# A change to a kernel

A Trainium2 kernel in raw Bass. Each change is traced through the code before it is run; then its result is given, and at the end why.

## The inputs

From the reference program:

~~~python
D_MODEL = 1024
BATCH = 1
SEQ = 512
DEPTH = 1
CTX_LEN = 256
GRID_W = 64
EXPAND = 2
D_INNER = EXPAND * D_MODEL
D_FOURIER = D_INNER // 4
FOURIER_GROUP = 64
N_FOURIER_GROUPS = D_FOURIER // FOURIER_GROUP
D_SSD = D_INNER - D_FOURIER
SSD_HEAD_DIM = 64
N_SSD_HEADS = D_SSD // SSD_HEAD_DIM
N_BC_GROUPS = 4
HEADS_PER_GROUP = N_SSD_HEADS // N_BC_GROUPS
D_STATE = 128
CONV_K = 3
CONV_CH = D_SSD + 2 * N_BC_GROUPS * D_STATE
CHUNK = 128
D_PROJ = 2 * D_FOURIER + D_SSD + CONV_CH + 2 * N_SSD_HEADS
PROJ_SPLITS = (D_FOURIER, 2 * D_FOURIER, 2 * D_FOURIER + D_SSD, 2 * D_FOURIER + D_SSD + CONV_CH)
EPS = 1e-6
DEPTH_2 = 2
HEAD_DIM = 64
HG_HEADS = 4
HG_WIDTH = HG_HEADS * HEAD_DIM
HG_CHUNK = 64
ATT_HEADS = 8
ATT_KV_HEADS = 2
ATT_WIDTH = ATT_HEADS * HEAD_DIM
ATT_KV_WIDTH = ATT_KV_HEADS * HEAD_DIM
WINDOW = 128
ROPE_THETA = 10000.0
SG_GROUPS = 4
SG_WIDTH = SG_GROUPS * HEAD_DIM
SG_CHUNK = 128
MIX_WIDTH = HG_WIDTH + ATT_WIDTH + SG_WIDTH
D_FF = 2816
N_NORMS = 8
def setup_inputs(seed=0):
    out = dict(first_inputs(seed))
    for name, value in second_inputs(seed + 1).items():
        if name != "x":
            out[name + "_2"] = value
    return out
def setup_inputs(seed=0):
    import zlib
    import numpy as np
    out = dict(_drawn_inputs(seed))
    spreads = {}
    factors = {'ctx': 8.0,
     'c_ctx': 8.0,
     'conv_b': 4.689,
     'd_skip': 4.04,
     'ssd_norm_w': 2.971,
     'b_fourier': 24.215,
     'attn_sinks_2': 8.0,
     'sg_ln_gain_2': 3.16,
     'hgrn_norm_gain_2': 3.584}
    for name, (base, spread) in spreads.items():
        noise = np.random.default_rng([zlib.crc32(name.encode()), seed]).standard_normal(out[name].shape)
        drawn = base * np.exp(spread * noise) if base else spread * noise
        out[name] = __import__('jax').numpy.asarray(drawn.astype(out[name].dtype))
    for name, factor in factors.items():
        out[name] = (out[name] * factor).astype(out[name].dtype)
    return out
~~~

## The kernel

This version passes the check below. Parts that the changes do not touch are left out, as marked.

~~~python
from contextlib import ExitStack
import numpy as np
import concourse.bass as bass
from concourse import mybir
F32 = mybir.dt.float32
F32R = mybir.dt.float32r
I32 = mybir.dt.int32
U8 = mybir.dt.uint8
ALU = mybir.AluOpType
ACT = mybir.ActivationFunctionType
AX = mybir.AxisListType
P = 128
# ... lines 13 to 25 left out
RING_STAGES = ("gu", "down", "out2", "gate", "proj")
UNIT = 8
DEPTH = 2
# ... lines 29 to 57 left out
for _layer in range(DEPTH):
    STREAM += [(("gu", _layer, 0), 2 * FT, KT), (("down", _layer, 0), KT, FT),
               (("in2", _layer), IN_T, KT), (("out2", _layer), KT, KT),
               (("gu", _layer, 1), 2 * FT, KT), (("down", _layer, 1), KT, FT),
               (("gate", _layer), KT, KT), (("proj", _layer), KT, PLE_T)]
WHOLE_UNITS = ADA_T * KT // UNIT
# ... lines 64 to 67 left out
def stream_plan(stages):
# ... lines 69 to 73 left out
    units = -(-block // UNIT)
    return first, tile, -(-units // SLOTS) * SLOTS
def accumulators(stages):
    bank, earlier, last, ring = [], [], {}, 0
    for name, n, _ in stages:
        if name[0] == "out2":
            ring = 0
        for m in range(n):
# ... lines 82 to 85 left out
            elif name[0] == "in2" and m == LEADS:
                bank.append(5)
            elif name == "out1":
# ... lines 89 to 103 left out
    def done(self, name, *keys, bank_of=None):
        s = self.sem(name)
        self.n[name] += 1
        for key in keys:
            assert (name, key) not in self.values, (name, key)
            self.values[name, key] = self.n[name]
        if bank_of is not None:
            self.freed[bank_of] = (name, self.n[name])
        return s, 1
    def after(self, name, key):
        if self.counted is None:
            return self.sem(name), 1
        return self.sem(name), self.counted[0][name, key]
# ... lines 117 to 128 left out
def fixed_tables():
# ... lines 130 to 144 left out
    for n, b in enumerate(LEVELS):
# ... lines 146 to 164 left out
def build(nc, a, out, counted, stages):
    first_block, first_tile, units = stream_plan(stages)
    acc_of, earlier = accumulators(stages)
    ctx = ExitStack()
    with ctx:
        ev = Events(nc, ctx, counted)
        done, after, bank_free = ev.done, ev.after, ev.bank_free
        base = -(-nc.sbuf_base // 32) * 32
        def at(name, offset, shape, dt=F32):
            return nc.alloc_sbuf_tensor_at(name, [P, *shape], dt, offset=base + offset)
        def loads(*names):
            return {n: ctx.enter_context(nc.semaphore(f"loaded_{n}")) for n in names}
        KB = 1024
        raw = at("raw", 0, [SLOTS, UNIT, P])
        whi = at("whi", 12 * KB, [SLOTS, UNIT, P], F32R)
        wlo = at("wlo", 24 * KB, [SLOTS, UNIT, P], F32R)
# ... lines 181 to 185 left out
        DYN = CONST + 15 * KB
# ... lines 187 to 193 left out
        par2 = at("par2", CONST + 6 * KB, [DEPTH, P2_COLS])
        lower = at("lower", CONST + 6 * KB + 640, [DEPTH, 2, 2])
# ... lines 196 to 207 left out
        MX = DYN + 39 * KB
        gate_b = at("gate_b", MX, [2, SEQ])
        key_k = at("key_k", MX + 4 * KB, [2, SEQ])
        diff = at("diff", MX + 8 * KB, [2, SEQ])
        q_dec = at("q_dec", MX + 12 * KB, [2, SEQ])
        k_dec = at("k_dec", MX + 16 * KB, [2, SEQ])
        hg_att = at("hg_att", MX + 20 * KB, [4, SEQ])
        k_tok = at("k_tok", MX + 28 * KB, [2, 4, P])
        v_tok = at("v_tok", MX + 32 * KB, [2, 4, P])
        state = at("state", MX + 36 * KB, [3, 2, P])
        tot = at("tot", MX + 48 * KB, [2, 4])
        e_tot = at("e_tot", MX + 48 * KB + 32, [2, 4])
# ... lines 220 to 230 stand in the diff
        ctx_raw = at("ctx_raw", DYN + 56 * KB, [KT, CTX])
        ctx_hi = at("ctx_hi", DYN + 40 * KB, [KT, CTX], F32R)
        ctx_lo = at("ctx_lo", DYN + 48 * KB, [KT, CTX], F32R)
        x_sq = at("x_sq", DYN, [KT, SEQ])
# ... lines 235 to 259 left out
        y_tok = [at(f"y_tok{g}", DYN + o * KB, [4, GC]) for g, o in enumerate((52, 58, 70, 24))]
# ... lines 261 to 280 left out
        ada_raw = [at(f"ada_raw{i}", o, [UNIT, P]) for i, o in
                   enumerate((36 * KB, 40 * KB, 44 * KB, DYN + 72 * KB, DYN + 76 * KB, DYN + 36 * KB, DYN + 88 * KB))]
        ada_hi = at("ada_hi", 48 * KB, [ADA_SPLIT, UNIT, P], F32R)
        ada_lo = at("ada_lo", 64 * KB, [ADA_SPLIT, UNIT, P], F32R)
# ... lines 285 to 288 left out
        join = at("join", DYN + 24 * KB + 192, [2])
        x_total = [inv_rms, sq_sum]
        ctx_total = at("ctx_total", DYN + 27 * KB, [CTX])
# ... lines 292 to 298 stand in the diff
        rot = table[:, C_ROT:C_ROT + P]
        banks = ctx.enter_context(nc.psum_tensor("banks", [P, 8, SEQ], F32))
        bank = [banks[:, i] for i in range(8)]
        acc = bank
        norm_bank = bank[4]
# ... lines 304 to 309 stand in the diff
        ctx_bank = [norm_bank, mix_bank[0]]
        raw_loaded = [ctx.enter_context(nc.semaphore(f"raw_loaded{i}")) for i in range(SLOTS)]
        ada_landed = [ctx.enter_context(nc.semaphore(f"ada_loaded{i}")) for i in range(ADA_SLOTS)]
        unit_split = ctx.enter_context(nc.semaphore("unit_split"))
        ld = loads("par1", "ctx", "dft_c", "dft_t", "x_again", "table", "masks", "par2", "pos", "h", *[f"mix{i}" for i in range(DEPTH)],
                   *[f"ple{i}" for i in range(DEPTH)])
# ... lines 316 to 324 left out
        def units_at(stage, m):
            return first_block[stage] // UNIT + m
# ... lines 327 to 344 left out
        def _(pool):
            unit_high = ev.sem("unit_high")
            split = [WHOLE_UNITS]
            def low_part(i):
                for s in (slice(n, n + 2) for n in range(0, UNIT, 2)):
# ... lines 350 to 357 left out
            def own_terms(g):
                pool.wait_ge(*after("cb_diag", ("x_own", g)))
                pool.tensor_tensor(y_tok[g][:, :, :].rearrange("p i (h f) -> p i h f", f=64),
                                   x_tok[:, :, g * GC:(g + 1) * GC].rearrange("p i (h f) -> p i h f", f=64),
                                   dt_tok[:, :, 6 * g:6 * g + 6].unsqueeze(3).broadcast_to([P, 4, 6, 64]), ALU.mult)\
# ... lines 363 to 375 left out
            for v in range(-6, HEADS):
                g, j = divmod(v + 6, 6)
                if g < GROUPS:
# ... lines 379 to 382 left out
                    elif j <= 4:
# ... lines 384 to 388 left out
            def low_rounds(upto):
                low_parts(min(upto, split[0] + (WHOLE_UNITS - split[0]) % SLOTS))
                begin, end = (split[0] - WHOLE_UNITS) // SLOTS, (upto - WHOLE_UNITS) // SLOTS
                if begin < end:
                    with pool.Fori(begin, end) as r:
                        for i in range(SLOTS):
                            pool.wait_ge(unit_high, r * SLOTS + (i + 1))
                            low_part(i).then_inc(unit_split, 1)
# ... lines 397 to 402 stand in the diff
        def mix1_hi(t):
            return xhi[:, t] if t < KT else mix_hi2[:, t - KT]
        def mix1_lo(t):
            return xlo[:, t] if t < KT else mix_lo2[:, t - KT]
        def units_to(q):
            layer, n = q
            return first_block[(("gu", layer, 0), ("in2", layer), ("gu", layer, 1), ("gate", layer))[n]] // UNIT
        @block.scalar
        def _(act):
# ... lines 412 to 421 left out
            def tile_ready(stage, m, k):
                used = (first_block[stage] + (m + 1) * k) // UNIT
# ... lines 424 to 437 left out
            def inverse_halves(key):
                for e in range(2):
                    dst = inv_rms[:, e * HALF:e * HALF + HALF]
                    act.wait_ge(*after("summed", (key, e)))
                    act.activation(dst, bank[4 + e][:, 0:HALF], ACT.Ln, scale=1.0 / D, bias=eps).then_inc(*done("log", (key, e)))
                    act.wait_ge(*after("log", (key, e)))
                    act.activation(inv_post[:, e], dst, ACT.Exp, scale=-0.5).then_inc(*done("inverse", (key, e)))
# ... lines 445 to 466 left out
            def inverse_root(*sums):
                for key, n, src, dst in sums:
                    act.wait_ge(*after("summed", key))
                    act.activation(dst, src, ACT.Ln, scale=1.0 / n, bias=eps).then_inc(*done("log", key))
                for key, n, src, dst in sums:
                    act.wait_ge(*after("log", key))
                    act.activation(dst, dst, ACT.Exp, scale=-0.5).then_inc(*done("inverse", key))
# ... lines 474 to 495 left out
            def hgrn_decays(layer, n):
# ... lines 497 to 499 left out
                act.activation(d[:, :, b:2 * b], d[:, :, b:2 * b], ACT.Exp)
                act.activation(d[:, :, 0:b], d[:, :, 0:b], ACT.Exp, scale=-1.0)\
                    .then_inc(*done("hg_exp", (layer, n)))
            def hgrn_chunk_decays(layer):
                act.wait_ge(*after("hg_diff", (layer, "end")))
                act.activation(diff[:, :, :], diff[:, :, :], ACT.Exp)
                act.activation(e_tot[:, :, :], tot[:, :, :], ACT.Exp)
                act.activation(gate_b[:, :, :], gate_b[:, :, :], ACT.Exp).then_inc(*done("hg_exp", (layer, "end")))
# ... lines 508 to 523 left out
            def attention_masks(layer):
                act.activation(ident_r[:], ident, ACT.Copy)
                act.activation(mask_r[:], table[:, C_AMASK:C_AMASK + 2 * P], ACT.Copy, scale=1.0 / SCALE)\
                    .then_inc(*done("att_exp", (layer, "mask")))
            def attention(layer):
                def value_tokens():
                    act.wait_ge(*after("att_vt", layer))
                    act.activation(va_tok[:, :, :], mix_bank[1][:].rearrange("p (n f) -> p n f", f=P), ACT.Copy)\
# ... lines 532 to 543 stand in the diff
                    k0 = 1 if i % 4 == 0 else 0
                    act.wait_ge(*after("att_turned", (layer, i)))
                    act.activation(probs_t[i % 2][:, :, k0:], turn_bank[i % 2][:].rearrange(
                        "p (e k f) -> p e k f", e=2, f=P)[:, :, k0:], ACT.Copy).then_inc(*done("att_pt", (layer, i)))
# ... lines 548 to 558 stand in the diff
                    elif i in (2, 3):
# ... lines 560 to 567 stand in the diff
                act.activation(z[:, 6:8], z[:, 6:8], ACT.Sigmoid).then_inc(*done("hg_act", ("hg_out_gate", layer)))
                log_and_exp()
            def gating_squares(layer):
                act.wait_ge(*after("sg_step", ("ln_x", layer)))
# ... lines 572 to 580 left out
            def first_block_act():
# ... lines 582 to 604 left out
                def modulated(k):
# ... lines 606 to 608 left out
                    act.activation(x_scaled[:, k], x_scaled[:, k], ACT.Identity, bias=mod[:, k, 0:1], scale=in_scale[:, k, 0:1])\
# ... lines 610 to 626 left out
                inverse_root(("ctx", D, mix_bank[0][:, 0:CTX], mix_bank[0][:, 0:CTX]))
# ... lines 628 to 647 left out
                for m in range(IN1A_T):
                    if m == 2:
                        rows_out(5)
                    elif m == 6:
# ... lines 652 to 656 left out
                    if m == DT0:
                        act.activation(dt_raw[:, 0:SEQ], acc[acc_of[t]][:], ACT.Identity, bias=par1[:, P1_DTB:P1_DTB + 1])\
                            .then_inc(*done("dt_raw", 0, bank_of=t))
                        act.activation(dt_raw[:, SEQ:], ctx_bank[0][:, 0:CTX], ACT.Identity,
                                       bias=par1[:, P1_DTB:P1_DTB + 1]).then_inc(*done("dt_raw", 1))
                    elif U0 <= m < ZF0:
                        act.activation(u_in[:, m - U0], acc[acc_of[t]][:], ACT.Copy).then_inc(*done("u", m - U0, bank_of=t))
                    elif m >= ZF0:
# ... lines 665 to 690 left out
                for n in range(2 * GROUPS):
                    g, d = divmod(n, 2)
                    if n == 6:
                        act.wait_ge(ld["masks"], 16 * (1 + 2 * (DT_ROWS // 16)))
                        act.activation(bias_rows[:, :, :], bias_pieces[:, :, :], ACT.Copy).then_inc(*done("dt_act", "bias"))
                    act.wait_ge(*after("state", n))
                    act.activation(h0[d][:, g * GC:(g + 1) * GC], bank[4 + n % 4][:, 0:GC], ACT.Copy).then_inc(*done("h0", n))
                for v in range(-6, HEADS):
# ... lines 699 to 720 left out
                    if v == 0:
                        act.wait_ge(*after("dt_step", ("dt_rows", 0)))
                        act.dma_start(pos[:].bitcast(I32), a["positions"].broadcast_to([P, SEQ])).then_inc(ld["pos"], 16)
# ... lines 724 to 752 left out
                for m in range(KT):
                    if m < OUT1_LEADS:
                        high_parts(first_block["out1"] // UNIT + OUT1_LEADS * MIX_T // UNIT + SLOTS - 1)
# ... lines 756 to 764 left out
            def conv_out(m):
# ... lines 766 to 768 left out
                if m >= C0:
                    act.activation(c_x[:, n], buf[:, 0:SEQ], ACT.Silu, bias=b).then_inc(*done("conv_out", m))
                elif m < XS0:
                    act.activation(b_x[:, n], buf[:, 0:SEQ], ACT.Silu, bias=b)
                    act.activation(buf[:, SEQ:], buf[:, SEQ:], ACT.Silu, bias=b).then_inc(*done("conv_out", m))
                else:
                    act.activation(buf[:, :], buf[:, :], ACT.Silu, bias=b).then_inc(*done("conv_out", m))
            def conv_tokens(m):
# ... lines 777 to 783 left out
                act.activation(tok[:, :, n * P:(n + 1) * P], mix_bank[1][:].rearrange("p (i f) -> p i f", f=P), ACT.Copy)
                dst = ctx_tokens[:, :, n * P:(n + 1) * P]
                act.activation(dst, mix_bank[2][:, 0:CTX].rearrange("p (i f) -> p i f", f=P), ACT.Copy)\
                    .then_inc(*done("conv_tok", m))
            def step_sizes_start():
# ... lines 789 to 791 left out
                act.activation(dt_small[:, 0:1], par1[:, P1_DTB + 1:P1_DTB + 2], ACT.Exp)
                act.activation(dt[1][:, :], dt[1][:, :], ACT.Exp, scale=-1.0).then_inc(*done("dt_act", "exp"))
            def step_sizes():
# ... lines 795 to 797 left out
                act.activation(dt[2][:, :], dt[2][:, :], ACT.Exp).then_inc(*done("dt_act", "weight"))
# ... lines 799 to 801 left out
                act.activation(dt_raw[:, 0:SEQ], cum[:, 0:SEQ], ACT.Exp).then_inc(*done("dt_act", "decay"))
# ... lines 803 to 848 left out
            def lower_bounds():
                act.wait_ge(*after("prepared", "logits"))
                act.activation(small[:, 8:12], small[:, 8:12], ACT.Exp).then_inc(*done("prepared_act", "logits"))
# ... lines 852 to 856 left out
            for layer in range(DEPTH):
                for s in range(4):
# ... lines 859 to 877 left out
                    elif s == 1:
# ... lines 879 to 907 left out
                        attention(layer)
                        y_out(("out2", layer), q, KT, y_dyn)
# ... lines 910 to 928 left out
        def _(v):
# ... lines 930 to 967 left out
            def mix_low(layer, t, src):
                v.wait_ge(*after("mix_high", (layer, t)))
                v.tensor_tensor(xlo[:, t], src, xhi[:, t].bitcast(F32), ALU.subtract)\
                    .then_inc(*done("mix_low", (layer, t)))
# ... lines 972 to 1000 left out
            def hgrn_diffs(layer, n):
# ... lines 1002 to 1004 left out
                v.tensor_tensor(dst, src, src[:, :, b - 1:b].broadcast_to([P, SEQ // b, 2 * b]), ALU.subtract)\
                    .then_inc(*done("hg_diff", (layer, n)))
            def hgrn_masked(layer, n):
# ... lines 1008 to 1012 left out
                m = masks[:, n].unsqueeze(1).broadcast_to([P, 4, P])
# ... lines 1014 to 1017 left out
            def hgrn_level(layer, n):
# ... lines 1019 to 1033 left out
                else:
                    v.tensor_tensor(diff[:, :, :].rearrange("p g (n f) -> p (g n) f", f=P),
                                    tot[:, :, :].rearrange("p g n -> p (g n)").unsqueeze(2).broadcast_to([P, 8, P]),
# ... lines 1037 to 1080 left out
                        .then_inc(*done("att_roped", ("att_rot_terms", (layer, i))))
                if 2 in parts:
                    v.wait_ge(*after("att_roped", ("att_rot_terms", (layer, i))))
                    v.tensor_tensor(zi, tmp[0][:], tmp[1][:], ALU.add).then_inc(*done("att_roped", (layer, i)))
# ... lines 1085 to 1096 stand in the diff
                        .then_inc(*done("att_shift", ("att_max2", (layer, i))))
# ... lines 1098 to 1116 stand in the diff
                        rotate(layer, 4, (i - 1,))
                    elif i in (4, 5, 7, 8):
                        hgrn_out(layer, i // 7, (i - 4) % 3)
                    elif i in (9, 11):
# ... lines 1121 to 1128 stand in the diff
                                       z[:, 10:12], ALU.mult, ALU.add).then_inc(*done("sg_step", ("ln_x", layer)))
            def gating_scale(layer):
                v.wait_ge(ld[f"mix{layer}"], 16)
                tri = table[:, C_TRI:C_TRI + P].unsqueeze(1).broadcast_to([P, 4, P])
# ... lines 1133 to 1138 left out
            def gating_out(layer):
                for g in range(2):
                    v.wait_ge(*after("sg_pe", ("sg_mixed", (layer, g))))
                    bias = mixpar[:, M2_SGB + g * P:M2_SGB + (g + 1) * P].unsqueeze(1).broadcast_to([P, 4, P])
                    v.tensor_tensor(z[:, 10 + g].rearrange("p (n f) -> p n f", f=P),
                                    acc[2 + g][:].rearrange("p (n f) -> p n f", f=P), bias, ALU.add)\
# ... lines 1145 to 1148 left out
            def prepare():
# ... lines 1150 to 1158 left out
                for l in range(DEPTH):
# ... lines 1160 to 1166 left out
                v.tensor_tensor(small[:, 8:12].rearrange("p (l g) -> p l g", l=2), small[:, 8:12].rearrange("p (l g) -> p l g", l=2),
                                small[:, 6:8].unsqueeze(1).broadcast_to([P, 2, 2]), ALU.mult).then_inc(*done("prepared", "probs"))
# ... lines 1169 to 1177 left out
                for l in range(DEPTH):
# ... lines 1179 to 1181 left out
            def prepare_angles():
# ... lines 1183 to 1194 left out
                for name, dst, turn in (("cos", cos_t, 0.25), ("sin", sin_t, 0.0)):
# ... lines 1196 to 1203 left out
                    for n, c in enumerate((c1, c2, c3)):
# ... lines 1205 to 1213 left out
            def first_block_dve():
# ... lines 1215 to 1223 left out
                def squares_added(key, dst, src):
                    v.wait_ge(*after("x_sq", key))
                    v.tensor_reduce(dst, src.rearrange("p k t -> p t k"), AX.X, ALU.add).then_inc(*done("x_added", key))
                def normed(key, dst, src, inverse):
                    n, t = src.shape[1:]
                    v.tensor_tensor(dst, src, inverse.unsqueeze(1).broadcast_to([P, n, t]), ALU.mult)\
                        .then_inc(*done("start_step", ("x_normed", key)))
                def modulation_half(e):
# ... lines 1232 to 1234 left out
                    v.tensor_tensor(mod[:, new], bank[TURNED][:, 2 * new.start:2 * new.stop].rearrange("p (m c) -> p m c", c=2),
                                    par1[:, P1_ADA + new.start:P1_ADA + new.stop].unsqueeze(2).broadcast_to([P, n, 2]), ALU.add)\
                        .then_inc(*done("start_step", ("mod", e)))
                    v.wait_ge(*after("start_step", ("mod", e)))
                    v.scalar_tensor_tensor(in_scale[:, k], mod[:, scales], 1.0,
                                           par1[:, P1_NORM + 4 * e:P1_NORM + 4 * e + 4].unsqueeze(2).broadcast_to([P, 4, 2]),
# ... lines 1241 to 1245 left out
                def in_low(k):
                    for c, (src, hi, lo) in enumerate(((x_scaled, xhi, xlo), (ctx_scaled, ctx_hi, ctx_lo))):
# ... lines 1248 to 1256 left out
                v.tensor_tensor(join[0:4], ident[0:4, 0:2], ident[0:4, 2:4], ALU.add).then_inc(*done("start_step", ("c_low", "join")))
# ... lines 1258 to 1265 left out
                normed("ctx", ctx_scaled[:, :, :], ctx_raw[:, :, :], mix_bank[0][:, 0:CTX])
# ... lines 1267 to 1285 left out
                for m in range(B0, U0):
                    if m == B0 + 5:
                        prepare()
                    if m == B0 + 2:
                        v.wait_ge(*after("mod_turned", "gate"))
                        v.tensor_tensor(mod[:, 2 * KT:], bank[6][:, 0:2 * KT].rearrange("p (m c) -> p m c", c=2),
                                        par1[:, P1_ADA + 2 * KT:P1_ADA + ADA_T].unsqueeze(2).broadcast_to([P, KT, 2]), ALU.add)\
# ... lines 1293 to 1304 left out
                for n in range(2 * GROUPS):
# ... lines 1306 to 1308 left out
                    v.tensor_tensor(ctx_weighted[n % 2][:, :, :].rearrange("p i (h f) -> p i h f", f=64),
                                    ctx_tok[:, :, g * GC:(g + 1) * GC].rearrange("p i (h f) -> p i h f", f=64),
                                    ctx_w_tok[:, :, d * HEADS + 6 * g:d * HEADS + 6 * g + 6].unsqueeze(3)
                                    .broadcast_to([P, 2, 6, 64]), ALU.mult).then_inc(*done("ctx_weighted", n))
# ... lines 1313 to 1317 left out
                v.wait_ge(*after("dt_act", "bias"))
# ... lines 1319 to 1451 left out
            def own_scale(g):
# ... lines 1453 to 1455 left out
                v.tensor_tensor(cbd, cbt[g % 2][:, :, :],
                                ident.unsqueeze(1).broadcast_to([P, 4, P]), ALU.mult).then_inc(*done("cb_diag", (g, 0)))
                v.wait_ge(*after("cb_diag", (g, 0)))
                v.tensor_reduce(dt_small[:, 0:4], cbd, AX.X, ALU.add).then_inc(*done("cb_diag", (g, 1)))
# ... lines 1460 to 1524 left out
            for layer in range(DEPTH):
                for s in range(4):
# ... lines 1527 to 1554 left out
                    elif s == 1:
# ... lines 1556 to 1582 left out
                        attention(layer)
# ... lines 1584 to 1611 left out
            boundary(before, y_dyn, "last", gains(DEPTH - 1, 7), None)
        @block.tensor
        def _(pe):
            def product(stage, tiles, k_tiles, hi, lo, source, key, after_first=None, leading=False, after_tile=None):
# ... lines 1616 to 1618 left out
                for ms, k in order:
                    x_h, x_l = (hi[:, k], lo[:, k]) if hi is not None else (mix1_hi(k), mix1_lo(k))
                    if leading and k == 0 and ms[0] == 0:
                        for e in range(2):
                            s = slice(e * HALF, e * HALF + HALF)
                            for m in ms:
                                t = first_tile[stage] + m
                                if e == 0 and earlier[t] is not None:
                                    pe.wait_ge(*(bank_free(earlier[t]) or (ev.sem("product"), 1)))
# ... lines 1628 to 1632 left out
                                pe.matmul(acc[acc_of[t]][:, s], whi[:, u % SLOTS, i], x_h[:, s], start=(e == 0), stop=False,
                                          skip_group_check=True)
                                pe.matmul(acc[acc_of[t]][:, s], wlo[:, u % SLOTS, i], x_h[:, s], start=False, stop=False,
                                          skip_group_check=True)
                    for m in ms if not (leading and k == 0 and ms[0] == 0) else []:
                        t = first_tile[stage] + m
                        if k == 0 and earlier[t] is not None:
                            pe.wait_ge(*(bank_free(earlier[t]) or (ev.sem("product"), 1)))
# ... lines 1641 to 1646 left out
                        pe.matmul(acc[acc_of[t]][:], whi[:, u % SLOTS, i], x_h, start=(k == 0), stop=False, skip_group_check=split)
                        pe.matmul(acc[acc_of[t]][:], wlo[:, u % SLOTS, i], x_h, start=False, stop=False, skip_group_check=split)
                    if leading and m < leads and k == k_tiles - 1:
                        after_first()
                    for m in ms:
# ... lines 1652 to 1655 left out
                        mm = pe.matmul(acc[acc_of[t]][:], whi[:, u % SLOTS, i], x_l, start=False, stop=(k == k_tiles - 1),
                                       skip_group_check=leading and m < leads)
                        keys = [("unit", u)] if i == UNIT - 1 else []
# ... lines 1659 to 1665 left out
            def place(stage, m, k, k_tiles, leads):
                b = first_block[stage] + (k * leads + m if m < leads else m * k_tiles + k)
                return b // UNIT, b % UNIT
            def sum_features(key, last, dst=None, srcs=None, lhs=None):
                srcs = srcs or [sq_sum[:]]
                pe.wait_ge(*last)
                for n, s in enumerate(srcs):
# ... lines 1673 to 1675 left out
            def sum_squares(key, name, q):
# ... lines 1677 to 1679 left out
                else:
# ... lines 1681 to 1683 left out
                    for e, s in enumerate(halves):
                        pe.matmul(bank[4 + e][:, 0:HALF], ones, sq_sum[:, s], start=True, stop=False)
                    if by_product:
                        pe.wait_ge(*after(name, (q, KT - 2)))
                        for e, s in enumerate(halves):
                            pe.matmul(bank[4 + e][:, 0:HALF], ones, tmp[1 + (KT - 2) % 2][:, s], start=False, stop=False)
                    for e, s in enumerate(halves):
# ... lines 1691 to 1693 left out
            def turn(dst, src):
                for n in range(4):
                    mm = pe.transpose(dst[:, n * P:(n + 1) * P], src[:, n * P:(n + 1) * P], ident)
# ... lines 1697 to 1712 left out
            def hgrn_step(layer, m):
# ... lines 1714 to 1716 left out
                elif m == 5 + levels:
# ... lines 1718 to 1723 left out
                elif m == 6 + levels:
# ... lines 1725 to 1732 left out
                elif m == 7 + levels:
                    for g in range(2):
# ... lines 1735 to 1737 left out
                        for n in range(4):
                            cs = slice(n * P, (n + 1) * P)
                            if n:
                                pe.matmul(bank[6 + g][:, cs], state[:, n - 1, g], q_dec[:, g, cs], start=True,
                                          stop=False, skip_group_check=True)
                            for e in range(2):
                                s = slice(64 * e, 64 * e + 64)
                                mm = pe.matmul(bank[6 + g][s, cs], v_tok[:, g, n, s], hg_att[:, 2 * g + e, cs],
                                               start=(n == 0), stop=True, skip_group_check=True)
                        mm.then_inc(*done("hg_o", (layer, g)))
                elif m == 8 + levels:
# ... lines 1749 to 1751 left out
            def rotated(layer, i):
# ... lines 1753 to 1756 left out
                elif i == 3:
                    pe.wait_ge(*after("hg_act", ("hg_o_copied", (layer, 1))))
                elif i == 4:
                    pe.wait_ge(*after("att_vtok", layer))
                pe.matmul(rot_bank[i], rot, z[:, zi], start=True, stop=True).then_inc(*done("att_rot", (layer, i)))
            def attention(layer):
                def score(i):
# ... lines 1764 to 1787 stand in the diff
                        pe.wait_ge(*after("att_roped", (layer, 3)))
# ... lines 1789 to 1798 stand in the diff
                    pe.wait_ge(*after("att_pt", (layer, i)))
                    if n == 0 and t >= 2:
                        pe.wait_ge(*after("mix_low", (layer, 4 + t - 2)))
                    elif n == 0 and t == 1:
                        pe.wait_ge(*after("att_roped", (layer, 4)))
                    k0 = 1 if n == 0 else 0
                    for e in range(2):
                        s = slice(64 * e, 64 * e + 64)
                        for k in range(k0, 2):
                            mm = pe.matmul(mix_bank[t % 2][s, n * P:(n + 1) * P], va_tok[:, n - 1 + k, s],
                                           probs_t[i % 2][:, e, k], start=(k == k0), stop=(k == 1))
                    mm.then_inc(*done("att_o", (layer, "part", i), *([(layer, t)] if n == 3 else [])))
                score(0)
                hgrn_step(layer, IN_T - 1)
                pe.wait_ge(*after("hg_act", ("hg_o_copied", (layer, 0))))
                turn(mix_bank[1], z[:, 13]).then_inc(*done("att_vt", layer))
# ... lines 1815 to 1823 stand in the diff
                        values(i - 1)
            def gating_step(layer, m):
                if m == 12:
# ... lines 1827 to 1830 left out
                elif m == 13:
                    sum_features((layer, "ln"), after("sg_act", ("ln_sq", layer)), acc[3][:], [ln_sq[:, 0], ln_sq[:, 1]])
                elif m == 15:
# ... lines 1834 to 1837 left out
                elif m == 16:
# ... lines 1839 to 1847 left out
            def first_block_pe():
                pe.wait_ge(*after("start_step", ("c_low", 0)))
                def modulation(u):
                    n, k = divmod(2 * u, KT)
                    if u in ADA_SLOT:
                        pe.wait_ge(*after("ada_low", u))
                        for part in (ada_hi, ada_lo):
                            for i in range(2):
                                mm = pe.matmul(mod_bank[n][0:4, :], c_parts[:, k + i], part[:, ADA_SLOT[u], 4 * i:4 * i + 4],
                                               start=(k == 0 and i == 0 and part is ada_hi),
                                               stop=(k == KT - 2 and i == 1 and part is ada_lo), skip_group_check=True)
                    else:
                        pe.wait_ge(*ada_loaded(u))
                        for i in range(2):
                            mm = pe.matmul(mod_bank[n][0:2, :], c_silu[:, k + i], ada_raw[u % ADA_SLOTS][:, 4 * i:4 * i + 4],
                                           start=False, stop=(k == KT - 2 and i == 1), skip_group_check=True)
# ... lines 1864 to 1873 left out
                def turn_rows(n):
# ... lines 1875 to 1877 left out
                    for m in range(4 * n, 4 * n + 4):
# ... lines 1879 to 1881 left out
                        else:
                            c = m - 2 * KT
                            mm = pe.matmul(bank[6][:, 2 * c:2 * c + 2], gate_rows[0:2, c * P:(c + 1) * P], ident[0:2, 0:2],
# ... lines 1885 to 1893 left out
                sum_features("ctx", after("x_added", "ctx"), mix_bank[0][:, 0:CTX], [ctx_total[:]])
# ... lines 1895 to 1902 left out
                for m in range(ZF0):
# ... lines 1904 to 1907 left out
                    elif m == 2:
# ... lines 1909 to 1926 left out
            def rest_of_out():
                for m in range(OUT1_LEADS, KT):
# ... lines 1929 to 1931 left out
                    for k in range(MIX_T):
# ... lines 1933 to 1939 left out
                        keys = [("unit", u)] * (i == UNIT - 1) + [("out1", m)] * (k == MIX_T - 1)
# ... lines 1941 to 1951 left out
            def in_leads(turn_last):
                for k in range(KT):
                    for m in range(IN1A_LEADS):
# ... lines 1955 to 1968 left out
                        keys = [("unit", u)] * (i == UNIT - 1) + [("in1a", m)] * last
# ... lines 1970 to 1973 left out
            def in_tile(stage, m, with_ctx):
                t, u = first_tile[stage] + m, first_block[stage] // UNIT + m
# ... lines 1976 to 1992 left out
            def turn_conv(m):
# ... lines 1994 to 1996 left out
                turn(mix_bank[1], buf if m >= XS0 else b_x[:, m - B0])
                for i in range(2):
                    mm = pe.transpose(mix_bank[2][:, i * P:(i + 1) * P], buf[:, SEQ + i * P:SEQ + (i + 1) * P], ident)
# ... lines 2000 to 2011 left out
            def wave(j):
# ... lines 2013 to 2015 left out
                elif j == 2:
                    pe.wait_ge(*after("wave_act", ("wave_tok_out", 3)))
                for c, cols in enumerate((slice(0, HALF + 1), slice(HALF + 1, SEQ))):
                    for i in range(4):
                        mm = pe.matmul(bank[4 + j][:, cols], four_tok[:, j, i, c], dft_t[:, i, cols], start=(i == 0), stop=(i == 3),
                                       skip_group_check=True)
                mm.then_inc(*done("four", j))
            def turn_steps():
                pe.wait_ge(*after("dt_step", ("dt_weight", 0)))
                pe.wait_ge(*after("zf", 1))
                for i in range(6):
                    pe.transpose(bank[1][:, i * 64:(i + 1) * 64], dt[2][0:64, i * P:(i + 1) * P], ident[0:64, 0:64])
                pe.wait_ge(*after("dt_act", "decay"))
                for n, src in enumerate((dt_raw, dt[1])):
                    for i in range(4):
                        c = (4 * n + i) * 64
                        mm = pe.transpose(bank[2][:, c:c + 64], src[0:64, i * P:(i + 1) * P], ident[0:64, 0:64])
# ... lines 2033 to 2274 left out
~~~

## The check

Each version is built for the chip and then run in the instruction-level simulator with its race detector on. The run must end, and the outputs must be finite and agree with the reference within bounds. A version can fail by a data race, a semaphore race, a deadlock, NaN or inf, wrong values, a read of memory that it has not written, or a refusal by the build. The simulator fills memory that was never written with NaN and refuses most reads of bytes that still belong to an earlier tile.

## Change 1, to the kernel above

~~~diff
--- before.py
+++ after.py
@@ -220,11 +220,11 @@
         hg_o = at("hg_o", MX + 40 * KB, [2, SEQ])
         hg_inverse = at("hg_inverse", MX + 28 * KB, [2, SEQ])
         va_tok = at("va_tok", MX, [4, P])
-        scores = [at(f"scores{i}", MX + 2 * KB * (8 + i), [2, 2 * P]) for i in range(3)]
+        scores = [at(f"scores{i}", MX + o * KB, [2, 2 * P]) for i, o in enumerate((16, 18, 20, 24))]
         probs_t = [at(f"probs_t{i}", MX + 2 * KB * (3 + i), [2, 2, P]) for i in range(2)]
         mask_r = at("mask_r", MX + 22 * KB, [2 * P], F32R)
         ident_r = at("ident_r", MX + 23 * KB, [P], F32R)
-        stat = [at(f"stat{i}", MX + 14 * KB + 64 * i, [7, 2]) for i in range(3)]
+        stat = [at(f"stat{i}", MX + 14 * KB + 64 * i, [7, 2]) for i in range(4)]
         ln_sq = at("ln_sq", MX + 44 * KB, [2, SEQ])
         sg_tok = ln_sq[:, :, :].rearrange("p g (n f) -> p (g n) f", f=2 * P)
         sg_w = at("sg_w", SM, [4, P])
@@ -292,7 +292,6 @@
         ple_raw = at("ple_raw", DYN + 16 * KB, [PLE_T, SEQ])
         ple_hi = at("ple_hi", DYN + 20 * KB, [PLE_T, SEQ], F32R)
         ple_lo = at("ple_lo", DYN + 24 * KB, [PLE_T, SEQ], F32R)
-        diagonal = [at(f"diagonal{i}", DYN + 92 * KB + KB * i, [2, P]) for i in range(2)]
         ident = table[:, C_ID:C_ID + P]
         ones = table[:, C_ONE:C_ONE + P]
         blk64 = table[:, C_BLK:C_BLK + P]
@@ -304,6 +303,7 @@
         mix_bank = bank[5:]
         rot_bank = [bank[i] for i in (2, 7, 4, 7, 6)]
         turn_bank = [norm_bank, mix_bank[2]]
+        score_bank = [banks[:, b:b + 2, c:c + 2 * P] for c in (0, 2 * P) for b in (2, 0)]
         inv_post = banks[:, 4:6, 0:HALF]
         y_normed = banks[:, 4:6, HALF:SEQ]
         mod_bank = [bank[i] for i in (0, 1, 2, 3, 6, 7)]
@@ -397,6 +397,17 @@
                     split[0] = WHOLE_UNITS + end * SLOTS
                 low_parts(upto)
             low_parts(WHOLE_UNITS + SLOTS * -(-(units_at("out1", 0) + 1 - WHOLE_UNITS) // SLOTS))
+            def attention(layer):
+                for i in range(16):
+                    w0, st = P if i % 4 == 0 else 0, stat[i % 4]
+                    pool.wait_ge(*after("att_probs", (layer, i)))
+                    for e in range(2):
+                        sc = scores[i % 4][:, e, w0:]
+                        pool.tensor_tensor(sc, sc, st[:, 6, e:e + 1].broadcast_to([P, 2 * P - w0]), ALU.mult)\
+                            .then_inc(*done("att_scaled", (layer, i, e)))
+            for layer in range(DEPTH):
+                low_rounds(first_block["out2", layer] // UNIT + 2)
+                attention(layer)
             low_rounds(units)
         def mix1(t):
             return zf[:, t] if t < FT4 else zs[:, t - FT4]
@@ -532,12 +543,12 @@
                         .then_inc(*done("att_vtok", layer))
                 def exps(i):
                     w0 = P if i % 4 == 0 else 0
-                    st, sc = stat[i % 3], scores[i % 3]
+                    st, sc = stat[i % 4], scores[i % 4]
                     act.wait_ge(*after("att_shift", (layer, i)))
-                    if i >= 3:
-                        act.wait_ge(*after("att_turned", (layer, i - 3)))
+                    if i >= 4:
+                        act.wait_ge(*after("att_turned", (layer, i - 4)))
                     for e in range(2):
-                        act.activation(sc[:, e, w0:], bank[2 - 2 * (i % 2) + e][:, w0:2 * P], ACT.Exp, bias=st[:, 1, e:e + 1],
+                        act.activation(sc[:, e, w0:], score_bank[i % 4][:, e, w0:], ACT.Exp, bias=st[:, 1, e:e + 1],
                                        scale=SCALE, accum_out=st[:, 3, e:e + 1])
                     act.activation(st[:, 4], st[:, 2], ACT.Exp).then_inc(*done("att_exp", (layer, i)))
                 def turned(i):
@@ -548,11 +559,11 @@
                 def heads_out(t):
                     act.wait_ge(*after("att_o", (layer, t)))
                     mix_high(layer, 4 + t, mix_bank[t % 2][:])
-                for i in range(16 + 2):
+                for i in range(16 + 3):
                     if i < 16:
                         exps(i)
-                    if 1 <= i <= 16:
-                        turned(i - 1)
+                    if 2 <= i <= 17:
+                        turned(i - 2)
                     if i == 0:
                         hgrn_norm(layer)
                         value_tokens()
@@ -560,8 +571,8 @@
                         gating_high(layer, i - 2)
                     elif i in (7, 10):
                         hgrn_high(layer, (i - 7) // 3)
-                    if i >= 5 and (i - 5) % 4 == 0:
-                        heads_out((i - 5) // 4)
+                    if i >= 6 and (i - 6) % 4 == 0:
+                        heads_out((i - 6) // 4)
             def gating_gelu(layer):
                 act.wait_ge(*after("z", (layer, 11)))
                 act.activation(z[:, 8:12], z[:, 8:12], ACT.Gelu_apprx_tanh).then_inc(*done("sg_act", ("gelu", layer)))
@@ -1085,12 +1096,12 @@
             def attention(layer):
                 def shifts(i):
                     t, w0 = i // 4, P if i % 4 == 0 else 0
-                    st = stat[i % 3]
+                    st = stat[i % 4]
                     sink = par2[:, layer, P2_SINK + 2 * t:P2_SINK + 2 * t + 2]
                     v.wait_ge(*after("att_scores", (layer, i)))
-                    if i >= 3:
-                        v.wait_ge(*after("att_turned", (layer, i - 3)))
-                    v.tensor_reduce(st[:, 0], banks[:, 2 - 2 * (i % 2):4 - 2 * (i % 2), w0:2 * P], AX.X, ALU.max)\
+                    if i >= 4:
+                        v.wait_ge(*after("att_turned", (layer, i - 4)))
+                    v.tensor_reduce(st[:, 0], score_bank[i % 4][:, :, w0:], AX.X, ALU.max)\
                         .then_inc(*done("att_shift", ("att_max", (layer, i))))
                     v.wait_ge(*after("att_shift", ("att_max", (layer, i))))
                     v.scalar_tensor_tensor(st[:, 1], st[:, 0], -SCALE, sink, ALU.mult, ALU.min)\
@@ -1098,19 +1109,16 @@
                     v.wait_ge(*after("att_shift", ("att_max2", (layer, i))))
                     v.tensor_tensor(st[:, 2], st[:, 1], sink, ALU.subtract).then_inc(*done("att_shift", (layer, i)))
                 def probabilities(i):
-                    st = stat[i % 3]
+                    st = stat[i % 4]
                     v.wait_ge(*after("att_exp", (layer, i)))
                     v.tensor_tensor(st[:, 5], st[:, 3], st[:, 4], ALU.add).then_inc(*done("att_probs", ("att_den", (layer, i))))
                     v.wait_ge(*after("att_probs", ("att_den", (layer, i))))
                     v.reciprocal(st[:, 6], st[:, 5]).then_inc(*done("att_probs", (layer, i)))
-                    v.wait_ge(*after("att_probs", (layer, i)))
-                    v.tensor_tensor(diagonal[i % 2][:, :, :], ident.unsqueeze(1).broadcast_to([P, 2, P]),
-                                    st[:, 6].unsqueeze(2).broadcast_to([P, 2, P]), ALU.mult).then_inc(*done("att_scaled", (layer, i)))
-                for i in range(16 + 3):
+                for i in range(16 + 4):
                     if i < 16:
                         shifts(i)
-                    if 1 <= i <= 16:
-                        probabilities(i - 1)
+                    if 2 <= i <= 17:
+                        probabilities(i - 2)
                     if i == 0:
                         rotate(layer, 3)
                     elif i < 4:
@@ -1121,8 +1129,8 @@
                         mix_low(layer, (i - 5) // 2, z[:, 8 + (i - 9) // 2])
                     elif i in (12, 13):
                         mix_low(layer, i - 12, hg_o[:, i - 12])
-                    if i >= 6 and (i - 6) % 4 == 0:
-                        mix_low(layer, 4 + (i - 6) // 4, mix_bank[(i - 6) // 4 % 2][:])
+                    if i >= 7 and (i - 7) % 4 == 0:
+                        mix_low(layer, 4 + (i - 7) // 4, mix_bank[(i - 7) // 4 % 2][:])
             def gating_center(layer):
                 v.wait_ge(*after("sg_pe", ("ln_mean", layer)))
                 v.scalar_tensor_tensor(z[:, 10:12], acc[2][:].unsqueeze(1).broadcast_to([P, 2, SEQ]), -1.0 / (2 * P),
@@ -1764,24 +1772,23 @@
                     t, n = divmod(i, 4)
                     if n == 0:
                         pe.wait_ge(*after("att_roped", (layer, t + 1)))
-                    if i >= 2:
-                        pe.wait_ge(*after("att_exp", (layer, i - 2)))
+                    if i >= 4:
+                        pe.wait_ge(*after("att_exp", (layer, i - 4)))
                     elif i == 0:
                         pe.wait_ge(*after("att_exp", (layer, "mask")))
                         pe.wait_ge(*after("mix_out", (layer, 3)))
-                    else:
+                    elif i == 2:
                         pe.wait_ge(*after("z", (layer, IN_T - 1)))
                     w0 = P if n == 0 else 0
-                    b = 2 - 2 * (i % 2)
+                    dst = score_bank[i % 4]
                     for e in range(2):
                         s = slice(64 * e, 64 * e + 64)
-                        pe.matmul(bank[b + e][:, w0:2 * P], z[s, 14 + t, n * P:(n + 1) * P],
-                                  z[s, 12, (n - 1) * P + w0:(n + 1) * P], start=True, stop=False)
+                        pe.matmul(dst[:, e, w0:], z[s, 14 + t, n * P:(n + 1) * P],
+                                  z[s, 12, (n - 1) * P + w0:(n + 1) * P], start=True, stop=False, skip_group_check=True)
                     for e in range(2):
-                        mm = pe.matmul(bank[b + e][:, w0:2 * P], ident_r[:], mask_r[:, w0:2 * P], start=False, stop=True)
+                        mm = pe.matmul(dst[:, e, w0:], ident_r[:], mask_r[:, w0:2 * P], start=False, stop=True, skip_group_check=True)
                     mm.then_inc(*done("att_scores", (layer, i)))
                 def turn_probs(i):
-                    pe.wait_ge(*after("att_scaled", (layer, i)))
                     if i == 0:
                         pe.wait_ge(*after("inverse", (layer, "hg", 1)))
                     elif i == 1:
@@ -1789,10 +1796,10 @@
                     if i >= 2:
                         pe.wait_ge(*after("att_pt", (layer, i - 2)))
                     for e in range(2):
+                        pe.wait_ge(*after("att_scaled", (layer, i, e)))
                         for k in range(1 if i % 4 == 0 else 0, 2):
                             c = (2 * e + k) * P
-                            mm = pe.matmul(turn_bank[i % 2][:, c:c + P], scores[i % 3][:, e, k * P:(k + 1) * P], diagonal[i % 2][:, e],
-                                           start=True, stop=True)
+                            mm = pe.transpose(turn_bank[i % 2][:, c:c + P], scores[i % 4][:, e, k * P:(k + 1) * P], ident)
                     mm.then_inc(*done("att_turned", (layer, i)))
                 def values(i):
                     t, n = divmod(i, 4)
@@ -1815,9 +1822,10 @@
                 rotated(layer, 3)
                 score(1)
                 rotated(layer, 4)
+                score(2)
                 for i in range(16 + 1):
-                    if i + 2 < 16:
-                        score(i + 2)
+                    if i + 3 < 16:
+                        score(i + 3)
                     if i < 16:
                         turn_probs(i)
                     if i:
~~~

### Trace

1. The diff, hunk by hunk.
- Buffers: `scores` goes from three slots to four, at MX+16, 18, 20 and 24 KB, and `stat` goes to four 56-byte slots 64 bytes apart.
- `diagonal` (2 KB) is removed.
- `score_bank` is new: index 0 is banks 2,3 columns 0:256; index 1 is banks 0,1 columns 0:256; index 2 is banks 2,3 columns 256:512; index 3 is banks 0,1 columns 256:512.
- GpSimd: a new `attention` does two in-place multiplies per i, incrementing `att_scaled` for keys (layer, i, e). It is preceded by `low_rounds(first_block["out2", layer] // UNIT + 2)`.
- ScalarE: modulo 4, `att_turned` wait on i-4, reads from `score_bank`, `turned(i - 2)`, `heads_out` one trip later.
- VectorE: the same shift by one, and no diagonal product.
- TensorE: `score(i)` waits `att_exp` i-4, and the `z` wait moves from i = 1 to i = 2. `turn_probs` uses `transpose` and waits per e. `score(2)` is issued before the loop, and the loop issues `score(i + 3)`.

2. SBUF slots. `scores[3]` covers MX+24..26 KB. `mask_r` ends at MX+23 KB and `ident_r` at MX+23.5 KB, so neither overlaps it. `hg_att` (MX+20..28 KB) held those bytes. Its last printed readers are the `hg_o` matmuls. The first write is `exps(3)`, after shifts(3), after `att_scores` 3, and matmuls complete in program order, so those reads are done. `stat[3]` at MX+14 KB+192 lies in the old `q_dec`, and the same chain orders it.

3. Is the in-place scaling ordered? GpSimd waits `att_probs` (layer, i), raised by the reciprocal, itself behind `att_exp` i. TensorE waits `att_scaled` (layer, i, e) before reading half e. Slot reuse at i+4 waits `att_turned` i in both `shifts` and `exps`. GpSimd touches only SBUF, and each multiply reads its own partitions. The diagonal formerly scaled columns by the query's reciprocal; scaling each partition before the transpose gives the same product. For i%4 = 0, only columns P:2P are scaled and only k = 1 is transposed. Values and never-written reads are in order here.

4. Can the new pipeline stall? First trips: shifts(4) needs turned 0, which needs probabilities(0) at VectorE trip 2. Middle: TensorE trip 5 runs score(8) (exp 4), turn_probs(5) (scaled 5, from VectorE trip 7, whose shifts(7) needs turned 3 and scores 7, issued on trip 4), then values(4), which needs pt 4 from ScalarE trip 6. `heads_out(0)` at ScalarE trip 6 needs att_o 0 from TensorE trip 4, which needs scaled 4 from VectorE trip 6. `mix_low` comes at VectorE trip 7. Last: turned(15) runs at i = 17, `heads_out(3)` at 18, `mix_low` for t = 3 at 19, all inside the ranges 19 and 20. No cycle appears in these waits.

5. GpSimd must finish two units past the start of `out2` before it scales anything. The ScalarE lines that raise `unit_high` for those units before attention are left out, so that order cannot be settled. The `Fori` path itself first aligns `split` to SLOTS and then finishes with `low_parts(upto)`.

6. Which accesses share a PSUM bank? Old scores i and i+1 used different bank pairs, and score(i+2), on i's pair, waited `att_exp` i-2 relative to itself. So TensorE wrote banks 2,3 only after both VectorE's maximum and ScalarE's Exp had finished with them. Now i and i+2 share a bank pair at different columns, and the wait goes back four.

7. First trips. score(0) writes banks 2,3 columns 128:256 and raises `att_scores` 0. VectorE then runs `tensor_reduce` over `score_bank[0][:, :, w0:]`, banks 2,3. TensorE reaches score(2) with only the `z` wait as its new guard, and the intervening `rotated(3)`/`rotated(4)` wait on `hg_o_copied` and `att_vtok`. Since ScalarE runs `exps(0)` before `value_tokens()`, `att_vtok` orders exp 0 ahead of score(2). This first pair is therefore closed.

8. Next pair: score(3) at TensorE trip 0 writes banks 0,1 columns 256:512. score(1) is in banks 0,1 columns 0:256, read by shifts(1) and exps(1). score(3) has i = 3: no `att_exp` wait, no `z` wait, no `att_roped` wait. Does anything earlier on TensorE cover exp 1? `att_vtok` is raised in ScalarE trip 0, before `exps(1)` in trip 1. Nothing covers it. VectorE or ScalarE may read banks 0,1 while TensorE writes them, in all four quadrants.

9. Middle trip: TensorE trip 3 issues score(6), banks 2,3 columns 256:512, after `att_exp` 2. score(4) in banks 2,3 columns 128:256 is read by shifts(4) and exps(4), which exp 2 does not cover. turn_probs(2) and values(1), issued just before, need scaled 2 and pt 1, and pt 1 comes at ScalarE trip 3, before `exps(4)`. Again open. Last: score(15) waits exp 11 while exps(13) reads the same banks 0,1.

10. Do disjoint columns excuse it? The Trainium skill's PSUM page says that two engines in one bank and quadrant at once raise `PSUM_COLLISION`, disjoint columns included, and that guarding goes by bank × quadrant and not by address. So this is a conflict, and it recurs at nearly every tile.

11. Could `start=True` damage the neighbour? It clears written bits over the whole bank, but the neighbour's mask matmul was issued earlier on TensorE and has completed in order. The data stay and nothing accumulates further. No wrong sum results. With e = 0 and e = 1 in separate banks, the two open groups do not meet.

12. The moved `z` wait: score(1), the first writer of banks 0,1, formerly waited `z` (layer, IN_T-1). It now relies on `rotated(3)`'s `hg_o_copied` (layer, 1). Whether ScalarE's copy of the last input tile precedes that event, and which bank that tile had, stand in lines left out. If not covered, this too is an unordered write against a read.

13. Weighing: slots, scaling and the printed waits hold. The bank sharing of i and i+2 without a wait on i is certain in the code, starting with score(3) against shifts(1)/exps(1). The moved `z` wait is a possible earlier race of the same kind. The forecast is a data race in the form of a PSUM bank conflict; the remaining doubt is whether the detector judges by bank or by bytes.

Verdict before the run: it fails with a data race (chance of passing: 35 in 100).

### Result

The version failed with a data race.

~~~text
PsumBankConflict: PSUM bank conflict (core 0): DVE READ(banks) and the earlier PE WRITE(banks) both use PSUM bank 1, partitions 0-31, and nothing orders them: the earlier instruction is PE instruction #4676 and engine DVE is only synchronized with PE instructions through #4663.
Prior Instruction I-12973 :  PE Matmult out=[dt.float32@banks_set+512:[[4096, 128], [1, 256]]] in=[dt.float32@z_76_set+595968:[[9216, 64], [1, 256]], dt.float32@z_76_set+597120:[[9216, 64], [1, 128]]] start_tensor_calc=True stop_tensor_calc=False tile_size=(64, 128) tile_position=(64, 0) 
Current Instruction I-5694 : DVE TensorTensor wait:S[product]>=183 out=[dt.float32@z_76_set+8704:[[9216, 128], [1, 512]]] in=[dt.float32@banks_set+512:[[4096, 128], [1, 512]], dt.float32@inv_rms_68_set:[[512, 128], [1, 512]]] op=AluOpType.mult  update:S[z]++1
~~~

## Trying a fix

Step 12: DVE's multiply writes z tile 17 (8704 / 512) from bank 1; PE #4676 is `score(1)`, e = 1, at banks+512, unguarded since the `z` wait moved. Steps 8 and 9's shared pairs need `att_exp` i - 2 too; four disjoint pairs would take all eight banks.

~~~diff
--- before.py
+++ after.py
@@ -1773,10 +1773,10 @@
                     if n == 0:
                         pe.wait_ge(*after("att_roped", (layer, t + 1)))
-                    if i >= 4:
-                        pe.wait_ge(*after("att_exp", (layer, i - 4)))
+                    if i >= 2:
+                        pe.wait_ge(*after("att_exp", (layer, i - 2)))
                     elif i == 0:
                         pe.wait_ge(*after("att_exp", (layer, "mask")))
                         pe.wait_ge(*after("mix_out", (layer, 3)))
-                    elif i == 2:
+                    else:
                         pe.wait_ge(*after("z", (layer, IN_T - 1)))
                     w0 = P if n == 0 else 0
~~~

`score(1)` again follows the last `z` read, and every later score follows both readers of its bank pair, because `exps` waits for `att_shift`. At trip j TensorE now needs exp j + 1, which needs scores j + 1 and turned j - 3, both issued earlier, so no cycle appears. The four slots and the GpSimd scaling stay. The remaining risk is the GpSimd ring position before `attention`, which rests on left-out lines. Chance of passing: 82 in 100.

The patched version passed the check.

The run, in the simulator and on no chip, shows that the two waits together leave no fault that the check finds. The patch cures the reported fault. The `att_exp` lines were tested by no run alone, so the need for them rests on the code and the bank rule. It gives up the overlap that four score regions were to allow: a score again waits for the Exp two before it, while the four SBUF slots and GpSimd's scaling stay.

## Why change 1 failed

The deciding rule, on the Trainium skill's PSUM page, is that two engines in one bank and quadrant need an order between them. Before the change the `else:` branch, taken at i = 1 alone, gave the first score in banks 0 and 1 that order. A chip could be harmed, depending on timing: half the tile's columns can be overwritten before the read, and simultaneous access raises `PSUM_COLLISION`.

The trace in hindsight. The trace's forecast was right, but its ranked cause was not the reported one. Step 12 raised the reported fault as a doubt resting on left-out lines, and the result confirms it. Its "ScalarE's copy of the last input tile" is false: the reader is a VectorE multiply.

The bank sharing of steps 8 to 10 stands in the code, but no run reported it. The patched version keeps the shared banks and orders them with `if i >= 2`. Step 13's doubt about bank or bytes stays open, since the reported columns overlap. Step 5's open question about the ring brought no stall in the patched version's run.

To carry over. When buffers are rotated more deeply and a wait moves to a later iteration, check which iteration first writes each PSUM bank, and that it is still ordered, by its own wait or an earlier one, after the other engines' reads of the same bank and quadrants, those of the preceding stage as well as those within the loop.
